# A change to a kernel

A Trainium2 kernel in raw Bass. Each change is traced through the code before it is run; then its result is given, and at the end why.

## The inputs

From the reference program:

~~~python
D_MODEL = 1024
BATCH = 1
SEQ = 256
DEPTH = 2
CHUNK = 64
N_MIXERS = 2
EPS = 1e-6
GDN_QK_HEADS = 8
GDN_V_HEADS = 16
GDN_HEAD_DIM = 128
GDN_QK_WIDTH = GDN_QK_HEADS * GDN_HEAD_DIM
GDN_V_WIDTH = GDN_V_HEADS * GDN_HEAD_DIM
GDN_CONV_CH = 2 * GDN_QK_WIDTH + GDN_V_WIDTH
GDN_IN_WIDTH = GDN_CONV_CH + GDN_V_WIDTH + 2 * GDN_V_HEADS
CONV_WIDTH = 4
FOX_HEADS = 16
FOX_HEAD_DIM = 64
FOX_WIDTH = FOX_HEADS * FOX_HEAD_DIM
FOX_IN_WIDTH = 4 * FOX_WIDTH + FOX_HEADS
Q_BLOCK = 128
N_LAYERS_A = (DEPTH + 1) // 2
N_LAYERS_B = DEPTH // 2
DEPTH_2 = 1
N_HEADS = 16
N_KV_HEADS = 2
GROUP = N_HEADS // N_KV_HEADS
HEAD_DIM = 64
WINDOW = 128
BLOCK = 128
ATTN_SCALE = 1.0 / math.sqrt(HEAD_DIM)
NEG_INF = -1e30
POOL_WINDOWS = (2, 4, 8, 16)
N_POOL_GROUPS = len(POOL_WINDOWS)
POOL_GROUP = 128
POOL_W = N_POOL_GROUPS * POOL_GROUP
Q_W = N_HEADS * HEAD_DIM
KV_W = N_KV_HEADS * HEAD_DIM
IN_W = Q_W + 2 * KV_W + POOL_W + 2 * D_MODEL
PEER_HEADS = 8
N_KEYS = 128
D_KEY = 256
def setup_inputs(seed=0):
    out = dict(first_inputs(seed))
    for name, value in second_inputs(seed + 1).items():
        if name != "x":
            out[name + "_2"] = value
    return out
def setup_inputs(seed=0):
    import zlib
    import numpy as np
    out = dict(_drawn_inputs(seed))
    spreads = {}
    factors = {'b_qn_w': 3.872, 'b_kn_w': 3.876, 'b_in_2': 2.671, 'attn_sinks_2': 6.22}
    for name, (base, spread) in spreads.items():
        noise = np.random.default_rng([zlib.crc32(name.encode()), seed]).standard_normal(out[name].shape)
        drawn = base * np.exp(spread * noise) if base else spread * noise
        out[name] = __import__('jax').numpy.asarray(drawn.astype(out[name].dtype))
    for name, factor in factors.items():
        out[name] = (out[name] * factor).astype(out[name].dtype)
    return out
~~~

## The kernel

This version passes the check below. Parts that the changes do not touch are left out, as marked.

~~~python
from contextlib import ExitStack
import concourse.bass as bass
from concourse import mybir
F32 = mybir.dt.float32
R32 = mybir.dt.float32r
B16 = mybir.dt.bfloat16
U32 = mybir.dt.uint32
ALU = mybir.AluOpType
ACT = mybir.ActivationFunctionType
AX_X = mybir.AxisListType.X
P = 128
D = 1024
KC = D // P
S = 256
TT = S // P
TW = 256
# ... lines 17 to 28 left out
N_ADA = 8
T_AIN = N_ADA
T_AOUT = T_AIN + 24
# ... lines 32 to 35 left out
T_AUP = T_PUP + 4
T_WO = T_AUP + 4
T_WQ = T_WO + 4
# ... lines 39 to 41 left out
def program(nc, x, c, norm_w, ada_w, ada_b, a_w_in, a_conv_w, a_A_log, a_dt_bias, a_norm_w, a_w_out,
# ... lines 43 to 46 left out
    with ctx:
# ... lines 48 to 53 left out
        WHI = sb("w_hi", [P, 2, KC, TW], R32)
        WLO = sb("w_lo", [P, 2, KC, TW], R32)
        XHI = sb("x_hi", [P, KC, S], R32)
        XLO = sb("x_lo", [P, KC, S], R32)
# ... lines 58 to 61 left out
        RAW = [at(0, 2048, RAW01), at(2048, 2048, RAW01), at(28672, 2048), at(30720, 2048)]
        RAW = [r.rearrange("p (k n) -> p k n", k=KC) for r in RAW]
# ... lines 64 to 124 left out
        hi_ready, lo_ready = sem("hi_ready"), sem("lo_ready")
        tile_done = sem("tile_done")
        bank_free = sem("bank_free")
# ... lines 128 to 142 left out
        g_sq, g_sum, g_ln, g_rn, g_norm, g_kqs, g_kk, g_k0, g_k0s, g_kks = (
# ... lines 144 to 146 left out
        h_row, h_eg, h_dta, h_dt, h_lt, h_xt, h_xm, h_xT, h_vT, h_bv, h_kd = (
            sem("h_row"), sem("h_eg"), sem("h_dta"), sem("h_dt"), sem("h_lt"), sem("h_xt"),
            sem("h_xm"), sem("h_xT"), sem("h_vT"), sem("h_bv"), sem("h_kd"))
# ... lines 150 to 173 left out
        MOD_SLOT = (2, 0)
# ... lines 175 to 196 left out
        def raw_slot(base, u):
            return (base + u) % 4
# ... lines 199 to 203 left out
        def w_slot(base, u):
            return (base - N_ADA + u) % 2
        def nth(i, g, n=1, stage=0, stages=1, more=0):
            return 2 * n * stages * i + (2 * n * stage + n * (g + 1) + more)
        class Round:
            def __init__(self, at_):
                self.at, self.side = at_, at_ % 2
                self.q, self.k = BLK[:, at_, :], BLK[:, 8 + at_, :]
                self.v = [BLK[:, 16 + 2 * at_ + g, :] for g in range(2)]
                self.heads = [2 * at_, 2 * at_ + 1]
                self.sq, self.rn, self.sum = SQ[at_ == 1], RN[at_ == 1], ps[6 if at_ == 0 else 7][:, :]
            def count(self, each, more=0):
                return each * self.at + more
            def nth(self, g, n=1, stage=0, stages=1, more=0):
                return self.count(2 * n * stages, 2 * n * stage + n * (g + 1) + more)
# ... lines 219 to 221 left out
        def tile_no(base, i, u):
            return 4 * i + (base - N_ADA + u + 1)
        def nth_pass(k, g, n=1):
            return n * (2 * k + g + 1)
        def product_no(base, i, u):
            return tile_no(base, i, u) - (8 if base >= T_BIN else 0)
        def bank(base, u):
            return ps[(base - N_ADA + u) % 2]
# ... lines 230 to 254 left out
        SQ, RN = [temp(512)], [temp(512)]
# ... lines 256 to 269 left out
        INVT = [ap.rearrange("p (m n) -> p m n", m=4) for ap in (temp(512), SQ[1])]
# ... lines 271 to 283 left out
        XPAIR = at(27904, 256).rearrange("p (m n) -> p m n", m=4)
# ... lines 285 to 291 left out
        XC = temp(128).rearrange("p (m n) -> p m n", m=4)
# ... lines 293 to 361 left out
        UTH, UTL = ([f[:, 1024 * s_:1024 * s_ + 1024] for s_ in (2, 3, 0, 1)] for f in (whf, wlf))
# ... lines 363 to 372 left out
        def _(sp):
            def load(base, i, u, w, col, rows=D):
                if base + u < N_ADA + 4:
                    sp.wait_ge(raw_free, base + u - N_ADA + 5)
                else:
                    sp.wait_ge(lo_ready, 4 * i + (base + u - N_ADA - 3))
                k = rows // P
                src = w[:, bass.ds(col, TW)].rearrange("(k p) n -> p k n", p=P)
                sp.dma_start(RAW[raw_slot(base, u)][:, 0:k, :], src).then_inc(raw_in[raw_slot(base, u)], 16)
# ... lines 382 to 445 left out
            sp.wait_ge(raw_free, 8 + N_ADA)
            for i in range(GQ):
                if i == 1:
                    sp.wait_ge(lo_ready, tile_no(T_AOUT, 0, 0))
                elif i:
                    sp.wait_ge(raw_free, 8 + N_ADA + i - 1)
                slot = MOD_SLOT[i % 2]
                sp.dma_start(RAW[slot], ada_w[1][:, TW * i:TW * i + TW].rearrange("(k p) n -> p k n", p=P)).then_inc(raw_in[slot], 16)
            for u, read, n in ((0, h_qd, GV), (2, h_vT, GV), (3, h_vT, GV), (1, h_s3, Round(GQ - 1).nth(1, 1, 2, 4))):
                if u == 1:
                    sp.wait_ge(raw_free, 8 + N_ADA + GQ - 1)
# ... lines 457 to 460 left out
            sp.wait_ge(raw_free, 8 + N_ADA + GQ)
# ... lines 462 to 482 left out
            def load_quads(u):
                sp.wait_ge(lo_ready, T_WQ + u - N_ADA - 3)
                slot = raw_slot(T_WQ, u)
                for q in range(4):
                    src = w_query[0, 256 * q:256 * q + 256, TW * u:TW * u + TW].rearrange("(k i) n -> i k n", i=32)
                    sp.dma_start(RAW[slot][32 * q:32 * q + 32, :, :], src).then_inc(raw_in[slot], 16)
# ... lines 489 to 492 left out
            sp.wait_ge(lo_ready, T_WQ + 6 - N_ADA)
# ... lines 494 to 499 left out
            sp.wait_ge(lo_ready, T_END - N_ADA)
# ... lines 501 to 525 left out
        def _(pool):
            steps = [0]
            def step(ins):
                steps[0] += 1
                ins.then_inc(pool_step, 1)
                pool.wait_ge(pool_step, steps[0])
# ... lines 532 to 576 left out
            pool.wait_ge(hi_ready, 1)
            pool.tensor_tensor(WLO[:, 0, :, :], RAW[0], WHI[:, 0, :, :].bitcast(F32), ALU.subtract).then_inc(lo_ready, 1)
            def scores(r):
                pool.wait_ge(g_kqs, r.count(1, 1))
                if r.at >= 2:
                    pool.wait_ge(h_o, r.count(2, -2))
                for g in range(2):
                    pool.wait_ge(h_dt, r.nth(g, 2))
                    pool.tensor_tensor(two(AT[r.side][g]), KQs, two(DT[g]), ALU.mult).then_inc(h_at, 1)
# ... lines 586 to 591 stand in the diff
                w = RAW[slot]
                pool.wait_ge(raw_in[slot], 16 * ((i + 1) // 2) + 16 * (T_AOUT // 4))
                for kk in range(KC):
                    pool.tensor_tensor(w[:, kk, :], w[:, kk, :], condT[:, kk:kk + 1].broadcast_to([P, TW]),
                                       ALU.mult).then_inc(mod_sum, 1)
                for half, done in ((4, 8), (2, 12), (1, 14)):
                    pool.wait_ge(mod_sum, 15 * i + (24 + done))
                    for kk in range(half):
                        pool.tensor_tensor(w[:, kk, :], w[:, kk, :], w[:, kk + half, :], ALU.add).then_inc(mod_sum, 1)
                if i + 1 < GQ:
                    scores(Round(i + 1))
# ... lines 603 to 612 left out
            def select(j):
                for g in range(2):
                    rows = slice(64 - 64 * g, 128 - 64 * g)
                    pool.tensor_copy(aQ[rows, g, :], ident[rows, bass.ds(2 * j + (64 - 63 * g), 1)].broadcast_to([64, S])).then_inc(a_nc, 1)
# ... lines 617 to 622 left out
            step(pool.iota(T1i, [[1, S]], base=1, channel_multiplier=0))
            step(pool.tensor_copy(T1, T1i))
            pool.sem_inc(t1_ready, 1)
            pool.wait_ge(bank_free, product_no(T_CIN, 0, 2) + 2)
            pool.wait_ge(inv_ready, 4)
            for j in range(4):
                src = BLK[:, 10 + j, :]
                for m in range(j + 1):
# ... lines 631 to 633 left out
                    step(pool.tensor_tensor(dst[:, sh:S], src[:, sh:S], src[:, 0:S - sh], ALU.add))
                    src = dst
                step(pool.tensor_tensor(src, src, INV[:, j, :], ALU.mult))
                pool.tensor_tensor(src, src, BLK[:, 10 + j, :], ALU.subtract).then_inc(pool_done, 1)
            with pool.Fori(0, 32) as i:
                for e in range(4):
                    pool.wait_ge(uth_ready, 4 * i + (e + 1))
                    pool.tensor_tensor(UTL[e], UT[e % 2], UTH[e].bitcast(F32), ALU.subtract).then_inc(utl_ready, 1)
            for u in range(2):
                pool.wait_ge(high_ready, u + 1)
                pool.tensor_tensor(VL[u], VRAW[u], VH[u].bitcast(F32), ALU.subtract).then_inc(utl_ready, 1)
        @block.scalar
        def _(act):
            def exp_and_ln():
                act.preload_act_table_set("natural_log_exp_and_others")
            def hi(base, i, u, k=KC):
                slot = w_slot(base, u)
                act.wait_ge(raw_in[raw_slot(base, u)], raw_count(base, i, u))
                act.wait_ge(tile_done, tile_no(base, i, u))
                act.activation(WHI[:, slot, 0:k, :], RAW[raw_slot(base, u)][:, 0:k, :], ACT.Copy).then_inc(hi_ready, 1)
            def product(base, i, u):
                act.wait_ge(tile_done, tile_no(base, i, u) + 2)
            def split_half(r, half, src, k=KC):
                ks = slice(half * k // 2, (half + 1) * k // 2)
                act.activation(XHI[:, ks, :], src[:, ks, :], ACT.Copy).then_inc(xhi_ready, 1)
            def split_x(r, src, used, k=KC):
                act.wait_ge(tile_done, used + 2)
# ... lines 661 to 670 left out
            def norm(r, scale, shift, eps, used, split):
# ... lines 672 to 675 left out
                for k in range(KC):
                    if k % 2 == 0:
                        act.wait_ge(nt_T, 4 * tr + k // 2 + 1)
                    src = ps[2 + k // 2][:, (k % 2) * S:(k % 2) * S + S]
                    if shift is None:
                        ins = act.activation(H[:, k, :], src, ACT.Copy, scale=scale(k))
# ... lines 682 to 684 left out
                    if k == KC // 2 - 1 or k == KC - 1:
                        act.wait_ge(nt_h, KC * tr + k + 1)
                        act.wait_ge(tile_done, used + 2)
# ... lines 688 to 692 left out
            hi(T_AIN, 0, 0)
            act.wait_ge(mod_cols, 3)
            def shifted_rows(l, vector_done, first):
# ... lines 696 to 700 left out
                def high(k):
# ... lines 702 to 705 left out
                    act.activation(XHI[:, k, :], H[:, k, :], ACT.Copy).then_inc(nt_h, 1)
# ... lines 707 to 731 left out
            def convolve(i, n, high=True):
# ... lines 733 to 735 left out
                act.activation(CR[n % 2], bank(T_AIN, n)[:, :], ACT.Copy).then_inc(bank_free, 1)
                act.wait_ge(bank_free, 4 * i + (n + 3))
# ... lines 738 to 753 left out
            def norms(r):
                if r.at >= 2:
                    act.wait_ge(g_norm, 2 * r.at)
# ... lines 757 to 760 left out
            def z_tile(u, func=ACT.Silu):
                product(T_AIN + 16, 0, u)
                act.activation(ZB[:, 2 * u:2 * u + 2, :], bank(T_AIN, u)[:, :], func).then_inc(bank_free, 1)
            def late_silu():
                act.wait_ge(bank_free, 2 + T_AOUT - N_ADA)
                act.activation(ZB[:, 12:16, :], ZB[:, 12:16, :], ACT.Silu).then_inc(z_late, 1)
                exp_and_ln()
            for u in range(6):
                hi(T_AIN + 16, 0, u + 2)
                z_tile(u)
                if u == 4:
                    act.wait_ge(cv_out, 16)
                    act.wait_ge(gate_acc, KC)
                    squares(Round(0))
                    squares(Round(1))
# ... lines 776 to 778 left out
            norms(Round(0))
            act.wait_ge(gate_acc, 2 * KC)
            norms(Round(1))
            def setup_keys(r):
# ... lines 783 to 785 left out
                act.activation(K0, K0P, ACT.Copy).then_inc(g_k0s, 1)
                if r.at:
                    act.wait_ge(h_at, r.count(2))
                act.activation(KQs, two(KQP), ACT.Copy).then_inc(g_kqs, 1)
# ... lines 790 to 801 left out
            def spread(r, part):
                rows = (slice(0, 64), slice(64, 128), slice(0, 64))[part]
                act.wait_ge(h_xx, r.count(12, 7 if part == 0 else 8))
                for q in range(rows.start, rows.stop, 32):
                    if part == 0:
                        act.activation(XPAIR[q:q + 32, :, q:q + 32], XC[q:q + 32, :, :], ACT.Copy).then_inc(h_spread, 1)
                    else:
                        act.activation(INVT[r.side][q:q + 32, :, q:q + 32], XC_T[q:q + 32, :, :], ACT.Copy).then_inc(h_spread, 1)
            def setup_v(r):
                for g in range(2):
                    act.wait_ge(h_vT, r.nth(g))
                    for cc in range(2):
                        act.activation(two(BV[r.side][g])[:, cc, :], ROWS[g][:, 256 + cc * 128:384 + cc * 128], ACT.Copy,
                                       scale=BT[:, cc, r.heads[g]:r.heads[g] + 1]).then_inc(h_bv, 1)
            def setup_kd(r):
                act.wait_ge(g_k0s, r.count(1, 1))
                for g in range(2):
                    act.wait_ge(h_dt, r.nth(g, 2))
                    act.activation(KD[r.side][g], K0, ACT.Copy, scale=two(DT[g])[:, 0, 127:128]).then_inc(h_kd, 1)
            def finish_first(r):
                for g in range(2):
                    act.wait_ge(h_s3, r.nth(g, 1, 0, 4))
                    act.activation(VN[g][:, 0:128], A2[g][:, 0:128], ACT.Copy).then_inc(h_c3, 1)
                for g in range(2):
                    act.wait_ge(h_s3, r.nth(g, 1, 1, 4))
                    act.activation(S1h[g], A2[g][:, 128:256], ACT.Copy).then_inc(h_c3, 1)
            def finish_second(r):
                for g in range(2):
                    act.wait_ge(h_s3, r.nth(g, 1, 3, 4))
                    act.activation(VN[g][:, 128:256], B2[g][:, 128:256], ACT.Copy).then_inc(h_c3, 1)
            def finish_out(r):
                if r.at:
                    act.wait_ge(h_out, r.count(2, 2))
                for g in range(2):
                    act.wait_ge(h_o, r.nth(g))
                    act.activation(OS[g], A2[g], ACT.Copy).then_inc(h_os, 1)
# ... lines 838 to 844 left out
            def inner(i, f, n):
# ... lines 846 to 849 left out
                else:
                    act.wait_ge(h_out, 2 + GQ)
                    act.wait_ge(tile_done, 24 + 2)
                    split_half(1, 0, ZB[:, 0:8, :])
                if i.at + 2 < GQ:
                    squares(Round(i.at + 2))
# ... lines 856 to 872 left out
                if i.at + 2 < GQ:
                    norms(Round(i.at + 2))
                if n:
                    setup_kd(n)
                if n is None:
                    hi(T_AOUT, 0, 1)
                if i.at == GQ - 2:
                    late_silu()
            hi(T_AIN + 16, 0, 8)
            setup_keys(Round(0))
# ... lines 883 to 891 stand in the diff
            finish_second(Round(GQ - 1))
            finish_out(Round(GQ - 1))
            finish_norms(Round(GQ - 1))
            for u in range(1, 4):
                hi(T_AOUT, 0, u + 1)
            act.wait_ge(h_out, 2 + GV)
            act.wait_ge(half_done, 1)
            split_half(2, 0, ZB[:, 8:16, :])
            act.wait_ge(tile_done, 28 + 2)
            split_half(2, 1, ZB[:, 8:16, :])
            for u in range(4):
                hi(T_AOUT + 4, 0, u + 1)
# ... lines 904 to 917 left out
            act.wait_ge(tile_done, 32 + 2)
            shifted_rows(1, ada_free, 10 + GQ)
            def evict_b(n, func=ACT.Copy):
                product(T_BIN, 0, n)
                act.activation(BLK[:, 2 * B_ORDER[n]:2 * B_ORDER[n] + 2, :], bank(T_BIN, n)[:, :], func).then_inc(bank_free, 1)
# ... lines 923 to 940 left out
            def turned(k):
                for g in range(2):
                    act.wait_ge(a_tp, nth_pass(k, g))
                    act.activation(aPT[g], ps[3 + 2 * g][:, 0:384], ACT.Copy).then_inc(a_pt, 1)
# ... lines 945 to 958 left out
            act.wait_ge(bank_free, product_no(T_BIN, 0, 5) + 2)
# ... lines 960 to 963 left out
            for k in range(8):
# ... lines 965 to 972 left out
                elif k < 6:
                    evict_b(first + 1)
                    act.wait_ge(bank_free, product_no(T_BIN, 0, first + 1) + 2)
# ... lines 976 to 980 left out
                else:
                    act.wait_ge(a_out, 1 + 4)
                    act.wait_ge(tile_done, 48 + 2)
# ... lines 984 to 1010 left out
            act.wait_ge(tile_done, 52 + 2)
            for k in range(KC):
                if k % 2 == 0:
                    act.wait_ge(nt_T, 8 + k // 2 + 1)
                act.activation(XHI[:, k, :], bo_block(k), ACT.Copy, scale=COLS[:, CMX + k:CMX + k + 1]).then_inc(nt_h, 1)
# ... lines 1016 to 1019 left out
            def project(n):
# ... lines 1021 to 1025 left out
                ins.then_inc(bank_free, 1)
            for n in range(12):
                hi(T_CIN, 0, n + 1)
                project(n)
                if n == 1:
                    act.wait_ge(c_turn, 1)
                    act.activation(cK, ps[6][:, :], ACT.Copy).then_inc(c_k, 1)
# ... lines 1033 to 1043 left out
            for it in range(8):
# ... lines 1045 to 1060 left out
                if it == 5:
                    act.wait_ge(a_out, 9 + 4)
                    act.activation(XHI[:, 4:8, :], BLK[:, 0:4, :], ACT.Copy).then_inc(xhi_ready, 1)
            act.wait_ge(a_out, 9 + 8)
            act.wait_ge(tile_done, 71 + 2)
            act.activation(XHI[:, 0:4, :], BLK[:, 4:8, :], ACT.Copy).then_inc(xhi_ready, 1)
# ... lines 1067 to 1070 left out
            act.activation(XHI[:, 4:8, :], MG[:, 0:4, :], ACT.Copy).then_inc(xhi_ready, 1)
            act.wait_ge(mg_done, 4)
            act.wait_ge(tile_done, 75 + 2)
            act.activation(XHI[:, 0:4, :], MG[:, 4:8, :], ACT.Copy).then_inc(xhi_ready, 1)
            def squares(u):
                act.wait_ge(bank_free, product_no(T_WO, 0, u) + 2)
# ... lines 1077 to 1083 left out
            for a in range(4):
                act.wait_ge(sk_T, a + 1)
                act.activation(SKT[:, 4 * a:4 * a + 4, :], ps[2 + a][:, :], ACT.Copy).then_inc(skt_ready, 1)
# ... lines 1087 to 1093 left out
            act.wait_ge(tile_done, 79 + 2)
            for k in range(KC):
                if k % 2 == 0:
                    act.wait_ge(nt_T, 12 + k // 2 + 1)
                act.activation(XHI[:, k, :], wo_block(k), ACT.Copy, scale=COLS[:, CFF + k:CFF + k + 1]).then_inc(nt_h, 1)
            def u_high(e0, i, k, each=4):
# ... lines 1100 to 1103 left out
                act.activation(UTH[e % 4], UT[e % 2], ACT.Copy).then_inc(uth_ready, 1)
            for n in range(PH):
# ... lines 1106 to 1109 left out
                act.activation(QP[:, n % 2, :], bank(T_WQ, n)[:, :], ACT.Copy).then_inc(bank_free, 1)
                if n == PH - 2:
# ... lines 1112 to 1114 left out
                    act.activation(SCS, SC[:, 0, :], ACT.Copy).then_inc(topk_copies, 1)
# ... lines 1116 to 1125 left out
            def fill_ones(n):
                o = 256 * E0 + 1024 * n
                act.activation(at(o, 1024).rearrange("p (a n) -> p a n", n=128), ones.unsqueeze(1).broadcast_to([P, 8, 128]),
                               ACT.Copy).then_inc(gw_ones, 1)
# ... lines 1130 to 1136 left out
            def v_high(u):
                act.wait_ge((v_in + u_in)[u], 16 if u < 2 else 16 + 64 * 64)
                act.wait_ge(a_ready, 126 + u)
                act.activation(VH[u], VRAW[u], ACT.Copy).then_inc(high_ready, 1)
            def firsts(i, n):
                act.wait_ge(topk_step, 49 * i + n)
                act.activation(TVA, TV, ACT.Copy).then_inc(topk_copies, 1)
                act.activation(TIF, TI, ACT.Copy).then_inc(topk_copies, 1)
# ... lines 1145 to 1152 left out
            with act.Fori(0, 7) as i:
                for k in range(8):
# ... lines 1155 to 1158 left out
                    if k == 1:
                        act.wait_ge(topk_step, 49 * i + 20)
                        act.activation(SCS, SC[:, bass.ds(i + 1, 1), :].rearrange("p a n -> p (a n)"), ACT.Copy).then_inc(topk_copies, 1)
# ... lines 1162 to 1192 left out
            for u in range(4):
                act.activation(GAH[:, u, :].unsqueeze(1), GW[:, u:u + 1, :], ACT.Copy).then_inc(high_ready, 1)
# ... lines 1195 to 1215 left out
        def _(v):
            def lo(base, i, u, k=KC):
                slot = w_slot(base, u)
                v.wait_ge(hi_ready, tile_no(base, i, u))
                v.tensor_tensor(WLO[:, slot, 0:k, :], RAW[raw_slot(base, u)][:, 0:k, :],
                                WHI[:, slot, 0:k, :].bitcast(F32), ALU.subtract).then_inc(lo_ready, 1)
            def product(base, i, u):
                v.wait_ge(tile_done, tile_no(base, i, u) + 2)
            def split_x_half(r, half, src, k=KC):
                ks = slice(half * k // 2, (half + 1) * k // 2)
                v.wait_ge(xhi_ready, 2 * r + half + 1)
                v.tensor_tensor(XLO[:, ks, :], src[:, ks, :], XHI[:, ks, :].bitcast(F32), ALU.subtract).then_inc(x_split, 1)
# ... lines 1228 to 1241 left out
            def residual(base, u, l):
                product(base, 0, u)
                cols = slice((u % 4) * TW, (u % 4) * TW + TW)
                if l is not None:
                    v.wait_ge(res_m, pieces[0])
                    r3 = two(RES)
                    v.tensor_tensor(r3, two(bank(base, u)[:, :]), bcast(GATE[:, l, cols], 2), ALU.mult).then_inc(bank_free, 1)
                    v.wait_ge(bank_free, product_no(base, 0, u) + 2)
                    v.tensor_tensor(X[:, :, cols], X[:, :, cols], r3, ALU.add).then_inc(res_m, 1)
                else:
                    v.tensor_tensor(X[:, :, cols], X[:, :, cols], two(bank(base, u)[:, :]), ALU.add).then_inc(bank_free, 1)
# ... lines 1253 to 1257 left out
            v.sem_inc(bank_free, 2)
# ... lines 1259 to 1304 left out
            def shifted_rows(l, vector_done):
# ... lines 1306 to 1309 left out
                def low(k):
                    v.wait_ge(nt_h, KC * l + k + 1)
                    v.tensor_tensor(XLO[:, k, :], H[:, k, :], XHI[:, k, :].bitcast(F32), ALU.subtract).then_inc(wo_lo, 1)
# ... lines 1313 to 1322 left out
            v.wait_ge(lo_ready, 1)
# ... lines 1324 to 1354 left out
            v.tensor_tensor(BGR, BG[0:16, :], BG3[0:16, :], ALU.subtract).then_inc(tail_dve, 1)
# ... lines 1356 to 1359 left out
            v.tensor_tensor(BGR, BGR, BGM, ALU.subtract).then_inc(tail_dve, 1)
            v.wait_ge(tail_dve, 12)
            v.tensor_copy(BG3[64:80, :], BGR).then_inc(tail_dve, 1)
            def convolve(i, u, low=True):
# ... lines 1364 to 1366 left out
                for n, (tap, b) in enumerate(((2, 0), (2, 1), (1, 0), (1, 1), (0, 0), (0, 1))):
# ... lines 1368 to 1370 left out
                    v.scalar_tensor_tensor(CY[u % 2][:, b, sh:S], CR[u % 2][:, b, 0:S - sh],
                                           COLS[:, bass.ds(8 * i + (2 * u + b + 32 * tap), 1)],
                                           CY[u % 2][:, b, sh:S], ALU.mult, ALU.add).then_inc(cv_acc, 1)
# ... lines 1374 to 1403 left out
            def normalised_q(r):
                v.wait_ge(g_rn, r.at + 1)
                v.scalar_tensor_tensor(r.q, r.q, P ** -0.5, r.rn[:, 0:256], ALU.mult, ALU.mult).then_inc(g_norm, 1)
            def normalised_k(r):
                v.tensor_tensor(r.k, r.k, r.rn[:, 256:512], ALU.mult).then_inc(g_norm, 1)
            def decays(r):
                if r.at:
                    v.wait_ge(h_kd, r.count(2))
                    v.wait_ge(h_at, r.count(2))
                for g in range(2):
                    v.wait_ge(h_eg, r.nth(g))
                    v.tensor_tensor(two(DT[g]), two(ROWS[g][:, 0:256]), bcast(negu, 2), ALU.add).then_inc(h_dta, 1)
            def keys(r):
                v.wait_ge(g_kk, r.count(1, 1))
                v.tensor_tensor(KKs, two(KKP), bcast(strict, 2), ALU.mult).then_inc(g_kks, 1)
            def betas(r):
                v.wait_ge(g_kks, r.count(1, 1))
                for g in range(2):
                    v.tensor_tensor(two(KKb[g]), two(ROWS[g][:, 256:512]), KKs, ALU.mult).then_inc(h_xm, 1)
            def lowers(r):
                for g in range(2):
                    v.wait_ge(h_dt, r.nth(g, 2))
                    v.wait_ge(h_xm, r.nth(g))
                    v.tensor_tensor(LT[r.side][g], KKb[g], DT[g], ALU.mult).then_inc(h_lt, 1)
            def starts(r):
                v.wait_ge(h_xT, r.count(1, 1))
                v.tensor_tensor(XC, LOWC.rearrange("p (m n) -> p m n", m=4), bcast(nm1, 4), ALU.mult).then_inc(h_xt, 1)
                v.wait_ge(h_xt, r.count(3, 1))
                v.tensor_tensor(XC, XC, bcast(id32, 4), ALU.add).then_inc(h_xt, 1)
                v.wait_ge(h_xt, r.count(3, 2))
                v.transpose(XC_T, XC).then_inc(h_xt, 1)
            def mask_level(r, j):
# ... lines 1436 to 1443 left out
                else:
                    v.tensor_copy(XPAIR[64:128, :, :], PA[64:128, 0:256].rearrange("p (m n) -> p m n", m=4)).then_inc(h_pm, 1)
            def close_level(r, j):
                v.wait_ge(h_d, r.count(6, j + 1))
                if j < 4:
                    xx = left(XC, j)
                    v.tensor_tensor(xx, xx, dense(PBC, j), ALU.subtract).then_inc(h_xx, 1)
                    v.wait_ge(h_xx, r.count(12, 2 * j + 1))
                    v.transpose(XC_T, XC).then_inc(h_xx, 1)
                elif j == 4:
                    done = PB[:, 0:256].rearrange("p (o m n) -> p o m n", o=2, m=4)
                    v.tensor_scalar(XPAIR[32:64, :, 0:32], done[32:64, 0, :, :], -1.0, None, ALU.mult).then_inc(h_xx, 1)
                    for q in (64, 0):
                        v.tensor_scalar(INVT[r.side][q:q + 32, :, q + 32:q + 64], done[q:q + 32, 1, :, :], -1.0, None,
                                        ALU.mult).then_inc(h_xx, 1)
                else:
                    v.tensor_scalar(INVT[r.side][0:64, :, 64:128], PB[0:64, 0:256].rearrange("p (m n) -> p m n", m=4), -1.0, None,
# ... lines 1461 to 1476 left out
            def modulator(r):
                v.wait_ge(raw_free, r.count(1, 8 + N_ADA + 1))
                v.tensor_scalar(MC[:, 2 * r.at:2 * r.at + 2], MODP, 1.0, None, ALU.mult).then_inc(ada_free, 1)
            def inner(i, f, n):
# ... lines 1481 to 1488 left out
                if f and f.at:
                    normed(Round(f.at - 1), 1)
                close_level(i, 1)
                if n:
                    keys(n)
# ... lines 1494 to 1497 left out
                if n:
                    decays(n)
# ... lines 1500 to 1502 left out
                if n:
                    betas(n)
                close_level(i, 3)
                mask_level(i, 4)
                if n:
                    lowers(n)
# ... lines 1509 to 1514 left out
                mask_level(i, 5)
                modulator(i)
                if f:
                    normed(f, 0)
                close_level(i, 5)
            v.sem_inc(h_out, 2)
            v.wait_ge(bias_in, 32)
            v.wait_ge(raw_free, 8 + N_ADA)
            gates(0, (ps[4], ps[5]))
# ... lines 1524 to 1539 stand in the diff
            remainder(Round(GQ - 1))
            for g in range(2):
                normed(Round(GQ - 1), g)
            v.wait_ge(ada_free, 10 + GQ)
            modulation(1, MC[:, 0:8], MC[:, 8:16], 4)
            for u in range(1, 4):
                lo(T_AOUT, 0, u + 1)
            split_x(2, ZB[:, 8:16, :])
            for u in range(3):
                lo(T_AOUT + 4, 0, u + 1)
            v.wait_ge(gate_ready, 2)
            for h in range(2):
                cols = slice(512 * h, 512 * h + 512)
                product(T_AOUT + 4, 0, 2 * h + 1)
# ... lines 1554 to 1558 left out
                if h == 0:
                    lo(T_AOUT + 4, 0, 4)
# ... lines 1561 to 1565 left out
            lo(T_BIN, 0, 1)
            lo(T_BIN, 0, 2)
            v.wait_ge(raw_free, 8 + N_ADA + GQ + 4)
            gates(1, ps[6:8])
            lo(T_BIN, 0, 3)
# ... lines 1571 to 1576 left out
            lo(T_BIN, 0, 4)
            lo(T_BIN, 0, 5)
# ... lines 1579 to 1581 left out
            v.tensor_tensor(fL, fL, fE, ALU.subtract).then_inc(b_y, 1)
# ... lines 1583 to 1589 left out
            for n in range(6, 8):
                lo(T_BIN, 0, n)
# ... lines 1592 to 1599 left out
            def queries_c(it):
                v.wait_ge(bank_free, product_no(T_CIN, 0, 11 + it // 2) + 2)
# ... lines 1602 to 1630 left out
            def split_low(r, half, to, src):
                v.wait_ge(xhi_ready, 2 * r + half + 1)
                v.tensor_tensor(XLO[:, to, :], src, XHI[:, to, :].bitcast(F32), ALU.subtract).then_inc(x_split, 1)
# ... lines 1634 to 1639 left out
            for k in range(6):
# ... lines 1641 to 1643 left out
                lo(T_BIN, 0, first + 1 if k % 2 == 0 else first + 3)
                queries_b(k + 1)
                if k % 2 == 0:
                    lo(T_BIN, 0, first + 2)
# ... lines 1648 to 1681 left out
            for k in range(KC):
                if k % 2 == 0:
                    v.wait_ge(nt_h, 16 + k + 2)
                v.scalar_tensor_tensor(XLO[:, k, :], bo_block(k), COLS[:, CMX + k:CMX + k + 1], XHI[:, k, :].bitcast(F32),
                                       ALU.mult, ALU.subtract).then_inc(wo_lo, 1)
# ... lines 1687 to 1715 left out
            def pool_up(u):
                product(T_PUP, 0, u)
                v.tensor_tensor(MG[:, 2 * u:2 * u + 2, :], two(bank(T_PUP, u)[:, :]), BLK[:, 22 + 2 * u:24 + 2 * u, :],
                                ALU.mult).then_inc(bank_free, 1)
# ... lines 1720 to 1741 left out
            for u in range(4):
# ... lines 1743 to 1748 left out
                v.tensor_tensor(two(RES), two(bank(T_AUP, u)[:, :]), BLK[:, 14 + 2 * u:16 + 2 * u, :], ALU.mult).then_inc(bank_free, 1)
                v.wait_ge(bank_free, product_no(T_AUP, 0, u) + 2)
# ... lines 1751 to 1761 left out
            v.wait_ge(bank_free, product_no(T_WO, 0, 3) + 2)
# ... lines 1763 to 1769 left out
            for k in range(KC):
                if k % 2 == 0:
                    v.wait_ge(nt_h, 24 + k + 2)
                v.scalar_tensor_tensor(XLO[:, k, :], wo_block(k), COLS[:, CFF + k:CFF + k + 1], XHI[:, k, :].bitcast(F32),
                                       ALU.mult, ALU.subtract).then_inc(wo_lo, 1)
# ... lines 1775 to 1944 left out
            for u in range(4):
                v.wait_ge(high_ready, 4 + u)
                v.tensor_tensor(GAL[:, u, :].unsqueeze(1), GW[:, u:u + 1, :], GAH[:, u, :].bitcast(F32).unsqueeze(1),
                                ALU.subtract).then_inc(low_ready, 1)
            for u in range(2, 4):
                v.wait_ge(high_ready, (3, 8)[u - 2])
                v.tensor_tensor(VL[u], VRAW[u], VH[u].bitcast(F32), ALU.subtract).then_inc(vl_ready, 1)
                if u == 2:
                    weigh_tile(55, groups)
            with v.Fori(0, 31) as i:
                for u in range(4):
                    v.wait_ge(high_ready, 8 * i + (2 * u + 9))
                    v.tensor_tensor(VL[u], VRAW[u], VH[u].bitcast(F32), ALU.subtract).then_inc(low_ready, 1)
                    v.wait_ge(high_ready, 8 * i + (2 * u + 10))
                    v.tensor_tensor(GAL[:, u, :].unsqueeze(1), GW[:, bass.ds(4 * i + (u + 4), 1), :],
                                    GAH[:, u, :].bitcast(F32).unsqueeze(1), ALU.subtract).then_inc(low_ready, 1)
# ... lines 1961 to 1970 left out
        def _(pe):
# ... lines 1972 to 1981 left out
            def columns_half(base, i, u, b, k=KC, turn=0):
                slot = w_slot(base, u)
                if b == 0:
                    pe.wait_ge(lo_ready, tile_no(base, i, u))
                    pe.wait_ge(bank_free, product_no(base, i, u))
                o = bank(base, u)
                for kk in range(k):
                    if b == 0:
                        x_halves(kk, k)
                    for n, (w, xx) in enumerate(((WHI, XHI), (WHI, XLO), (WLO, XHI))):
                        ins = mm(o[:, b * S:b * S + S], w[:, slot, kk, b * P:b * P + P], xx[:, (kk + turn) % KC, :],
                                 start=(kk == 0 and n == 0), stop=(kk == k - 1 and n == 2))
                if b == 1:
                    ins.then_inc(tile_done, 1)
# ... lines 1996 to 1998 left out
            def tokens_tile(base, i, u, turn=0):
                slot = w_slot(base, u)
                pe.wait_ge(lo_ready, tile_no(base, i, u))
                pe.wait_ge(bank_free, product_no(base, i, u))
# ... lines 2003 to 2010 left out
                ins.then_inc(tile_done, 1)
# ... lines 2012 to 2022 left out
            pe.sem_inc(tile_done, 2)
# ... lines 2024 to 2074 left out
            def gate_rows(w, bank, u):
                for kk in range(KC):
                    ins = mm(bank[:, (u % 2) * TW:(u % 2) * TW + TW], CONDR[:, kk, :], w[:, kk, :],
# ... lines 2078 to 2084 left out
            norm_sums(Round(0))
            norm_sums(Round(1))
# ... lines 2087 to 2089 left out
            columns_tile(T_AIN, 0, 22)
# ... lines 2091 to 2099 left out
            def setup_keys(r):
                pe.wait_ge(g_norm, r.count(2, 2))
# ... lines 2102 to 2127 left out
            def modulator(r):
                pe.wait_ge(mod_sum, r.count(15, 24 + 15))
                pe.wait_ge(ada_free, r.count(1, 10))
                for cc in range(2):
                    ins = mm(MODP[:, cc:cc + 1], RAW[MOD_SLOT[r.side]][:, 0, cc * 128:cc * 128 + 128], ones[:, 0:1], start=True, stop=True)
                ins.then_inc(raw_free, 1)
            def level_p(r, j):
# ... lines 2135 to 2151 left out
                else:
                    for m in range(4):
                        at_ = 128 * (m % 2)
                        ins = mm(PA[64:128, 64 * m:64 * m + 64], lt[m // 2][0:64, at_ + 64:at_ + 128], XPAIR[0:64, m, :],
                                 start=True, stop=True)
                ins.then_inc(h_p, 1)
            def level_d(r, j):
# ... lines 2159 to 2179 left out
                else:
                    for m in range(4):
                        ins = mm(PB[0:64, 64 * m:64 * m + 64], XPAIR[64:128, m, :], INVT[r.side][64:128, m, 64:128],
                                 start=True, stop=True)
                ins.then_inc(h_d, 1)
            def finish(r, step):
                for g in range(2):
                    if step == 0:
                        pe.wait_ge(h_xx, r.count(12, 12))
                        pe.wait_ge(h_spread, r.count(6, 6))
# ... lines 2190 to 2195 stand in the diff
                        pe.wait_ge(h_kd, r.nth(g))
                        mm(A2[g][:, 128:256], KD[r.side][g], VN[g][:, 0:128], start=True, stop=True).then_inc(h_s3, 1)
                    elif step == 2:
                        pe.wait_ge(h_c3, r.nth(g, 1, 1, 3))
                        mm(B2[g][:, 0:128], r.k[:, 128:256], S1h[g], start=True, stop=True).then_inc(h_s3, 1)
                    elif step == 3:
                        pe.wait_ge(h_og, r.nth(g, 1, 0, 2))
                        mm(B2[g][:, 128:256], INVT[r.side][:, 2 * g + 1, :], R1[g], start=True, stop=True).then_inc(h_s3, 1)
                    elif step == 4:
                        pe.wait_ge(h_c3, r.nth(g, 1, 2, 3))
# ... lines 2206 to 2213 left out
            def inner(i, f, n):
# ... lines 2215 to 2236 left out
                if n:
                    setup_values(n)
                level_p(i, 4)
                level_d(i, 4)
                if f:
                    finish(f, 5)
                if n:
                    setup_low(n)
                level_p(i, 5)
                modulator(i)
# ... lines 2247 to 2263 stand in the diff
                for t, kk in order:
                    o = ps[2 + 2 * t + u // 2][:, (u % 2) * TW:(u % 2) * TW + TW]
                    for n, (xx, w) in enumerate(((XHI, WHI), (XLO, WHI), (XHI, WLO))):
                        ins = mm(o, xx[:, kk, t * P:t * P + P], w[:, slot, kk, :],
                                 start=(kh == 0 and u % 2 == 0 and kk == 0 and n == 0),
                                 stop=(kh == 1 and kk == KC - 1 and n == 2), skip_group_check=True)
                return ins
            by_token = [(t, kk) for t in range(TT) for kk in range(KC)]
            by_half = [[(t, kk) for t in range(TT) for kk in range(4 * h, 4 * h + 4)] for h in range(2)]
            pe.wait_ge(h_orn, 2 * (GQ - 1))
            finish(Round(GQ - 1), 0)
            pe.wait_ge(lo_ready, tile_no(T_AOUT, 0, 0))
            pe.wait_ge(x_split, 4)
            for step in range(1, 6):
                ins = out_products(0, 0, by_token[3 * step - 3:3 * step if step < 5 else 16])
                if step == 5:
                    ins.then_inc(tile_done, 1)
                finish(Round(GQ - 1), step)
            for u in range(1, 4):
                pe.wait_ge(lo_ready, tile_no(T_AOUT, 0, u))
                if u < 3:
                    out_products(u, 0, by_token).then_inc(tile_done, 1)
                else:
                    out_products(u, 0, by_half[0]).then_inc(half_done, 1)
                    out_products(u, 0, by_half[1]).then_inc(tile_done, 1)
            for u in range(4):
                pe.wait_ge(lo_ready, tile_no(T_AOUT + 4, 0, u))
# ... lines 2291 to 2296 left out
                ins.then_inc(tile_done, 1)
# ... lines 2298 to 2317 left out
            def values(j):
                pe.wait_ge(bank_free, product_no(T_BIN, 0, 6 + 3 * (j // 2)) + 2)
# ... lines 2320 to 2361 left out
            columns_half(T_BIN, 0, 6, 0)
            sums(0)
            columns_half(T_BIN, 0, 6, 1)
            pe.wait_ge(b_y, 7)
            for k in range(8):
# ... lines 2367 to 2371 left out
                for n, b in halves[0:1]:
                    columns_half(T_BIN, 0, n, b)
                if k % 2 == 0:
                    sums(k + 1)
                for n, b in halves[1:2]:
                    columns_half(T_BIN, 0, n, b)
# ... lines 2378 to 2400 left out
            for n in range(12):
                columns_tile(T_CIN, 0, n)
                if n == 1:
                    pe.wait_ge(bank_free, product_no(T_CIN, 0, 0) + 2)
# ... lines 2405 to 2437 left out
            slot = w_slot(T_AUP, 3)
            pe.wait_ge(lo_ready, tile_no(T_AUP, 0, 3))
            pe.wait_ge(bank_free, product_no(T_AUP, 0, 3))
            for half in range(2):
# ... lines 2442 to 2446 left out
                ins.then_inc(half_done if half == 0 else tile_done, 1)
            slot = w_slot(T_WO, 0)
            pe.wait_ge(lo_ready, tile_no(T_WO, 0, 0))
            pe.wait_ge(bank_free, product_no(T_WO, 0, 0))
# ... lines 2451 to 2457 left out
            ins.then_inc(tile_done, 1)
# ... lines 2459 to 2468 left out
            pe.wait_ge(bank_free, product_no(T_WO, 0, 3) + 2)
# ... lines 2470 to 2484 left out
            def scores(i, u):
                pe.wait_ge(bank_free, product_no(T_WQ, i, u) + 2)
# ... lines 2487 to 2508 left out
            pe.wait_ge(bank_free, product_no(T_WQ, 1, 3) + 2)
# ... lines 2510 to 2530 left out
            def hidden_part(e, first, last):
# ... lines 2532 to 2534 left out
                for m in range(first, last):
                    w, xx = ((UTH, XHI), (UTH, XLO), (UTL, XHI))[m % 3]
# ... lines 2537 to 2595 left out
~~~

## The check

Each version is built for the chip and then run in the instruction-level simulator with its race detector on. The run must end, and the outputs must be finite and agree with the reference within bounds. A version can fail by a data race, a semaphore race, a deadlock, NaN or inf, wrong values, a read of memory that it has not written, or a refusal by the build. The simulator fills memory that was never written with NaN and refuses most reads of bytes that still belong to an earlier tile.

## Change 1, to the kernel above

~~~diff
--- before.py
+++ after.py
@@ -586,6 +586,10 @@
                 for g in range(2):
                     pool.wait_ge(h_eg, r.nth(g))
                     pool.tensor_tensor(QD[r.side][g], EG[g], r.q[:, 128:256], ALU.mult).then_inc(h_qd, 1)
+            pool.wait_ge(lo_ready, tile_no(T_AIN, 0, 23))
+            pool.wait_ge(hi_ready, tile_no(T_AOUT, 0, 0))
+            pool.tensor_tensor(WLO[:, w_slot(T_AOUT, 0), :, :], RAW[raw_slot(T_AOUT, 0)],
+                               WHI[:, w_slot(T_AOUT, 0), :, :].bitcast(F32), ALU.subtract).then_inc(lo_ready, 1)
             scores(Round(0))
             for i in range(GQ):
                 slot = MOD_SLOT[i % 2]
@@ -883,9 +887,9 @@
             z_tile(6, ACT.Copy)
             setup_rows(Round(0))
             setup_decays(Round(0))
-            z_tile(7, ACT.Copy)
             setup_v(Round(0))
             setup_kd(Round(0))
+            z_tile(7, ACT.Copy)
             act.wait_ge(raw_free, 8 + N_ADA)
             rounds(inner)
             finish_first(Round(GQ - 1))
@@ -1524,16 +1528,15 @@
             for r in (Round(0), Round(1)):
                 normalised_q(r)
                 normalised_k(r)
-            keys(Round(0))
-            lo(T_AIN + 16, 0, 8)
-            decays(Round(0))
-            betas(Round(0))
-            lowers(Round(0))
             v.memset(XPAIR[0:32, :, 32:64], 0.0)
             v.memset(INVT[0], 0.0)
-            starts(Round(0))
             v.wait_ge(g_norm, 4)
             v.memset(INVT[1], 0.0)
+            keys(Round(0))
+            betas(Round(0))
+            decays(Round(0))
+            lowers(Round(0))
+            starts(Round(0))
             rounds(inner)
             lo(T_AOUT, 0, 1)
             normed(Round(GQ - 2), 1)
@@ -2190,6 +2193,8 @@
                         pe.wait_ge(h_bv, r.nth(g, 2))
                         if r.at:
                             pe.wait_ge(h_orn, Round(r.at - 1).nth(g))
+                        else:
+                            pe.wait_ge(bank_free, 2 + T_AOUT - N_ADA)
                         mm(A2[g][:, 0:128], INVT[r.side][:, 2 * g, :], BV[r.side][g][:, 0:128], start=True, stop=True).then_inc(h_s3, 1)
                     elif step == 1:
                         pe.wait_ge(h_c3, r.nth(g, 1, 0, 3))
@@ -2247,17 +2252,28 @@
                 if i.at + 2 < GQ:
                     norm_sums(Round(i.at + 2))
                 level_d(i, 5)
+            def last_columns(steps):
+                o, slot = bank(T_AIN, 23), w_slot(T_AIN, 23)
+                for b, kk in steps:
+                    for n, (w, xx) in enumerate(((WHI, XHI), (WHI, XLO), (WLO, XHI))):
+                        ins = mm(o[:, b * S:b * S + S], w[:, slot, kk, b * P:b * P + P], xx[:, kk, :],
+                                 start=(kk == 0 and n == 0), stop=(kk == KC - 1 and n == 2))
+                return ins
+            steps = [(b, kk) for b in range(2) for kk in range(KC)]
             setup_keys(Round(0))
-            columns_half(T_AIN, 0, 23, 0)
+            pe.wait_ge(lo_ready, tile_no(T_AIN, 0, 23))
+            pe.wait_ge(bank_free, product_no(T_AIN, 0, 23))
+            last_columns(steps[0:2])
             pe.wait_ge(tail_dve, 15)
             pe.wait_ge(tail_nbe, 1)
             setup_rows(Round(0))
-            columns_half(T_AIN, 0, 23, 1)
+            last_columns(steps[2:7])
             pe.wait_ge(cv_out, 16)
             setup_values(Round(0))
+            last_columns(steps[7:12])
             setup_low(Round(0))
             pe.wait_ge(gate_ready, 2)
-            pe.wait_ge(bank_free, 2 + T_AOUT - N_ADA)
+            last_columns(steps[12:16]).then_inc(tile_done, 1)
             rounds(inner)
             def out_products(u, kh, order):
                 slot = w_slot(T_AOUT + 4 * kh, u)
~~~

### Trace

1. Hunks in order.
- Pool: before `scores(Round(0))`, adds the low split of tile `T_AOUT`, u=0, with waits on `lo_ready` and `hi_ready`. It writes WLO slot 0, reads RAW[0] and WHI slot 0, and adds 1 to `lo_ready`.
- Scalar: `z_tile(7, ACT.Copy)` moves behind `setup_v(Round(0))` and `setup_kd(Round(0))`.
- Vector: `lo(T_AIN + 16, 0, 8)` goes. The round-0 order becomes memsets, keys, betas, decays, lowers, starts; it was keys, lo, decays, betas, lowers, memsets, starts.
- PE `finish`, step 0: for round 0, adds `pe.wait_ge(bank_free, 2 + T_AOUT - N_ADA)`.
- PE prologue: tile 23 in `bank(T_AIN, 23)` = ps[1] is cut into steps 0:2, 2:7, 7:12, 12:16 between the setups. The `bank_free` wait before `rounds(inner)` goes.

2. Pool low split: do the counts match what was removed? `tile_no(T_AIN + 16, 0, 8)` = 16+8+1 = 25 and `tile_no(T_AOUT, 0, 0)` = 24+0+1 = 25. `w_slot` = 24 % 2 = 0. `raw_slot` = 32 % 4 = 0. The removed line split the same tile.
- Before overwriting WLO slot 0, tile 22 must have been consumed. `hi` for number 25 waits `tile_done` >= 25, which is tile 22 (number 23) plus the initial 2. The pool waits `hi_ready` >= 25, so it inherits that order.
- RAW[0] was loaded before `hi` read it, since `hi` waits `raw_in`.
- The operand form is the same as the earlier pool line on WLO slot 0: all SBUF, no PSUM, so legal for this engine.

3. `lo_ready` now gets count 25 from the pool and its neighbours from the vector engine. Can they pass each other? Below: the pool waits `lo_ready` >= `tile_no(T_AIN, 0, 23)` = 24, so all earlier splits are counted. Above: vector's `lo(T_AOUT, 0, 1)` comes after `rounds(inner)`, whose `modulator` waits on `raw_free` from PE, which waits `mod_sum`, including the i=1 load. That load is issued only after `sp.wait_ge(lo_ready, tile_no(T_AOUT, 0, 0))` = 25. So number 26 follows number 25. The same wait keeps the load from overwriting RAW[0] too early.

4. PE tile 23. `columns_half` with b=0 waited `lo_ready` 24 and `bank_free` `product_no` = 24; both are written out in the new code. The `x_halves` call is dropped; its body is left out, but XHI/XLO were used by `columns_tile(T_AIN, 0, 22)` just before on the same queue, so the split waits had already been met.
- Accumulation: steps 0..7 are b=0, kk 0..7; steps 8..15 are b=1, kk 0..7. Slices 0:2, 2:7, 7:12, 12:16 cover all 16 once, in order. The `start` at b=1, kk=0 clears bits of ps[1], as the Trainium skill's PSUM page describes, but only after b=0, kk=7 has been issued, and PE matmuls complete in program order. No open group in ps[1] is damaged by that start.
- `tile_done` 26 comes from the last part.

5. Does the later `tile_done` 26 form a cycle? `z_tile(7)` needs 26. PE reaches it after `setup_values` and `setup_low`. Scalar does `setup_rows`, `setup_decays`, `setup_v`, `setup_kd` before `z_tile(7)`, so it does not hold those setups back for tile 23. In this order no cycle appears. The bodies of `setup_low` and `setup_decays` are left out, but vector's keys, betas, decays and lowers do not wait on `tile_done`.

6. The moved `bank_free` 26 wait. It guards ps[0]/ps[1] against the evacuation by `z_tile(6)` and `z_tile(7)`. The placement of A2, B2, PA, PB and MODP is left out, so it cannot be confirmed that only `finish` touches those banks. `out_products` uses ps[2..5] while `finish` is interleaved, which fits A2/B2 lying outside 2..5. This stays open as a possible fault, not a shown one.

7. Vector order. What does each moved function wait on?
- `keys`: `v.wait_ge(g_kk, r.count(1, 1))`, which is 1 from PE's `setup_keys(Round(0))`. It writes KKs.
- `betas`: `v.wait_ge(g_kks, r.count(1, 1))`, which is 1, incremented by `keys` itself. It then reads `two(ROWS[g][:, 256:512])` and KKs and writes KKb.
- `decays`: `v.wait_ge(h_eg, r.nth(g))`, then reads `two(ROWS[g][:, 0:256])`.
- `lowers`: waits `h_dt` and `h_xm`.

Only `decays` carries a wait that follows the row products. Who orders the read in `betas`?

8. ROWS is filled for a round by PE's `setup_rows`, to judge by its name and the semaphore `h_row`; its body is left out. In the passing order `decays(Round(0))` ran first, and `h_eg` is an exponential taken from those rows, so `betas` inherited completion of `setup_rows`. The steady-state `inner` keeps that order too: `decays(n)` stands above `betas(n)`.

9. Now by hand, round 0. PE: `setup_keys(0)` raises `g_kk` to 1, then two steps of tile 23 (six matmuls), then the waits on `tail_dve` 15 and `tail_nbe` 1, then `setup_rows(0)`. Vector: the memsets, `g_norm` >= 4, `g_kk` >= 1, `keys` raises `g_kks` to 1, `betas` goes at once. Nothing vector has waited on lies after `setup_keys` in PE's stream. `tail_dve` runs from vector to PE, so it orders nothing in the needed direction. `g_norm` is vector's own counter.

So the read of `ROWS[g][:, 256:512]` and PE's write of it are unordered. The intervening PE work makes it likely that `betas` reads before, or while, the rows are written.

10. Could an earlier vector wait cover it? `normalised_q` waits `g_rn`, and the memsets wait on nothing. All come before `setup_rows`. After `betas`, `decays` does wait `h_eg`, one function too late. The bytes may hold earlier PSUM contents or nothing; what lay there before is left out. Wrong numbers would also follow, since KKb would carry a wrong beta.

11. Ranking. The missing order in `betas(Round(0))` holds on every schedule, and the race detector meets it at the first round as a PE write against a VectorE read of one PSUM bank. The PSUM page's warning about two engines on one bank and quadrant applies to that pair. The ps[0]/ps[1] question of step 6 comes later and is only possible. A read of unwritten PSUM or wrong values would be consequences of the same fault. The forecast is a data race on ROWS.

Verdict before the run: it fails with a data race (chance of passing: 5 in 100).

### Result

The version failed with a data race.

~~~text
PsumBankConflict: PSUM bank conflict (core 0): PE WRITE(ps6) and the earlier DVE READ(ps6) both use PSUM bank 6, partitions 0-31, and nothing orders them: the earlier instruction is DVE instruction #215 and engine PE is only synchronized with DVE instructions through #214.
Prior Instruction I-4101 : DVE TensorTensor wait:S[g_kks]>=1 out=[dt.float32@arena_set+19328:[[32768, 128], [1, 256]]] in=[dt.float32@ps6_set+256:[[512, 128], [1, 256]], dt.float32@arena_set+18048:[[32768, 128], [1, 256]]] op=AluOpType.mult  update:S[h_xm]++1
Current Instruction I-7616 :  PE Matmult wait:S[g_k0s]>=1 out=[dt.float32@ps6_set:[[512, 128], [1, 512]]] in=[dt.bfloat16@arena_set+53760:[[65536, 128], [1, 512]], dt.bfloat16@small_set+2428:[[5248, 128], [0, 128]]] start_tensor_calc=True stop_tensor_calc=True tile_size=(128, 128) tile_position=(0, 0)  update:S[h_row]++1
~~~

## Trying a fix

Step 9 found this fault. DVE instruction #215, which updates `h_xm`, is `betas(Round(0))` reading columns 256 onward of `ps6` after only `g_kks` >= 1; PE's write updating `h_row` is `setup_rows(Round(0))`. PE is synchronized with DVE through #214 only. `decays` must come first, as in `inner`.

~~~diff
--- before.py
+++ after.py
@@ -1534,6 +1534,6 @@
             v.memset(INVT[1], 0.0)
             keys(Round(0))
+            decays(Round(0))
             betas(Round(0))
-            decays(Round(0))
             lowers(Round(0))
             starts(Round(0))
~~~

`decays` waits `h_eg` for both heads, which follows the row products, so the later read in `betas` is ordered after PE's writes. No count changes, and `lowers` still follows both. Neither `h_eg` nor the row setup needs tile 23 finished, so no new cycle appears. The remaining risk is step 6: the later `bank_free` wait may leave an access to banks 0 or 1 unguarded in left-out lines. That weighs less than the evidence for a cure. Chance of passing: 85 in 100.

The patched version passed the check.

The run confirms that `decays` before `betas` orders the row read, and the check found no second fault; the patched version was not run on a chip. The patch cures the fault and gives up only the swap of these two calls. "must come first" is too strong for the reported pair alone: a `v.wait_ge(h_eg, 2)` before `betas` would order that pair. That `h_eg` follows the row products was a guess at left-out lines when the patch was written. The run bears it out, since `h_eg` is the only semaphore that `decays(Round(0))` waits on. The message shows that the row product waits for `g_k0s` >= 1; that nothing else in the row setup needs tile 23 finished rests on left-out lines and on the run.

## Why change 1 failed

The rule that decides the case is in the message: accesses of two engines to one PSUM bank and quadrant need an order. The passing kernel had it from `v.wait_ge(h_eg, r.nth(g))` in `decays(Round(0))`, which held the in-order vector queue before `betas`.

A chip would be harmed (not run): `betas` can read what the bank held before the rows, and by the Trainium skill's PSUM page, overlapping accesses raise an error and give wrong data.

The trace in hindsight. The forecast was right. Steps 7 to 9 decided it.

Step 10 is false in "the memsets wait on nothing": `v.wait_ge(g_norm, 4)` stands before `v.memset(INVT[1], 0.0)`. It is vector's own counter, as step 9 says, so the conclusion stands. Step 7's "Only `decays` carries a wait that follows the row products" is likely too narrow, since `lowers` waits `h_dt`, which likely follows the rows too.

Step 1 gives the old order as "memsets, starts", but `v.memset(INVT[1], 0.0)` stood after `starts(Round(0))`, behind the `g_norm` wait. Step 6 is too wide in "`out_products` uses ps[2..5] while `finish` is interleaved": only the calls with u=0 are interleaved, and they use ps[2] and ps[4]. Neither slip touches the forecast.

Steps 5, 6 and 8 rested partly on left-out bodies. The moved `bank_free` wait, step 6's open doubt, is also in the patched version, which passed the check.

To carry over. When calls on an in-order engine are swapped, list for each moved function the semaphore that orders its reads and writes against other engines, and check whether that wait actually stood in the neighbour that used to run first.
